# A change to a kernel

A Trainium2 kernel in raw Bass. Each change is traced through the code before it is run; then its result is given, and at the end why.

## The inputs

From the reference program:

~~~python
D_MODEL = 1024
BATCH = 1
SEQ = 1024
DEPTH = 2
N_MEM = 256
EPS = 1e-6
MLA_HEADS = 8
MLA_NOPE = 64
MLA_ROPE = 32
MLA_V = 64
MLA_Q_RANK = 256
MLA_KV_RANK = 128
ROPE_THETA = 10000.0
Q_BLOCK = 128
SSM_HEADS = 4
SSM_HEADDIM = 64
SSM_INNER = SSM_HEADS * SSM_HEADDIM
SSM_GROUPS = 2
SSM_STATE = 64
SSM_CONV = 4
SSM_CHUNK = 128
SSM_XBC = SSM_INNER + 2 * SSM_GROUPS * SSM_STATE
LRU_WIDTH = 256
LRU_BLOCKS = 4
LRU_BLOCK = LRU_WIDTH // LRU_BLOCKS
LRU_CONV = 4
LRU_C = 8.0
MEM_HEADS = 4
MEM_HEAD_DIM = D_MODEL // MEM_HEADS
D_FF = 4 * D_MODEL
MLA_OUT = MLA_HEADS * MLA_V
MIX_WIDTH = MLA_OUT + SSM_INNER + LRU_WIDTH
IN_SPLITS = (
    MLA_Q_RANK,
    MLA_KV_RANK,
    MLA_ROPE,
    SSM_INNER,
    SSM_INNER,
    SSM_GROUPS * SSM_STATE,
    SSM_GROUPS * SSM_STATE,
    SSM_HEADS,
    LRU_WIDTH,
    LRU_WIDTH,
)
D_IN_PROJ = sum(IN_SPLITS)
kernel_name = "hymba_mla_ssd_rglru_trunk"
~~~

The reference program's inputs, by name, type and shape:

~~~text
x: float32 [1, 1024, 1024]
mem: float32 [1, 256, 1024]
positions: int32 [1, 1024]
mix_norm_g: float32 [2, 1024]
w_in: float32 [2, 1024, 1700]
mla_q_norm_g: float32 [2, 256]
mla_kv_norm_g: float32 [2, 128]
mla_w_uq: float32 [2, 256, 768]
mla_w_ukv: float32 [2, 128, 1024]
mla_out_g: float32 [2, 512]
ssm_conv_w: float32 [2, 4, 512]
ssm_conv_b: float32 [2, 512]
ssm_dt_bias: float32 [2, 4]
ssm_a_log: float32 [2, 4]
ssm_d: float32 [2, 4]
ssm_norm_g: float32 [2, 256]
lru_conv_w: float32 [2, 4, 256]
lru_conv_b: float32 [2, 256]
lru_w_a: float32 [2, 4, 64, 64]
lru_b_a: float32 [2, 4, 64]
lru_w_i: float32 [2, 4, 64, 64]
lru_b_i: float32 [2, 4, 64]
lru_lambda: float32 [2, 256]
lru_out_g: float32 [2, 256]
w_out: float32 [2, 1024, 1024]
xattn_norm_g: float32 [2, 1024]
mem_norm_g: float32 [2, 1024]
w_mq: float32 [2, 1024, 1024]
w_mk: float32 [2, 1024, 1024]
w_mv: float32 [2, 1024, 1024]
w_mo: float32 [2, 1024, 1024]
mlp_norm_g: float32 [2, 1024]
w_mlp1: float32 [2, 1024, 4096]
w_mlp2: float32 [2, 4096, 1024]
final_norm_g: float32 [1024]
~~~

## The kernel

This version passes the check below. Parts that the changes do not touch are left out, as marked.

~~~python
from contextlib import ExitStack
import numpy as np
import concourse.bass as bass
from concourse import mybir
F32 = mybir.dt.float32
F32R = mybir.dt.float32r
I32 = mybir.dt.int32
BF16 = mybir.dt.bfloat16
ALU = mybir.AluOpType
ACT = mybir.ActivationFunctionType
AX = mybir.AxisListType
P = 128
DEPTH = 2
T = 1024
HT = 512
NBLK = T // P
D = 1024
DC = D // P
NMEM = 256
EPS = 1e-6
HEADS, NOPE, ROPE, DV = 8, 64, 32, 64
DQ = NOPE + ROPE
QR, KVR = 256, 128
SH, SP_, SN, SG = 4, 64, 64, 2
SI = SH * SP_
LW = 256
# ... lines 27 to 31 left out
TILE = 1024
# ... lines 33 to 36 left out
T_CQ, T_CKV, T_MISC, T_XR, T_GT, T_Z, T_XS, T_B, T_C = 0, 2, 3, 4, 6, 8, 10, 12, 13
# ... lines 38 to 94 left out
PER_LAYER = {"ld_small": 16, "raw_ready0": 448, "raw_ready1": 448, "ld_lru": 16, "ld_wv": 16, "ld_rope": 32, "ld_wh0": 64,
             "ld_wh1": 64, "ld_mem": 16, "blk_ready0": 496, "blk_ready2": 496, "blk_ready3": 496, "blk_ready1": 496,
# ... lines 97 to 114 stand in the diff
    def __call__(self, ins):
# ... lines 116 to 121 left out
def trunk(nc, xT, memT, posb, ropec, small, final_g, wt, wv, wh, lruw, outT):
    ctx = ExitStack()
    base = 16512
    K = 1024
    def at(name, offset, shape, dt=F32):
        return nc.alloc_sbuf_tensor_at(name, shape, dt, offset=base + offset, align_bytes=4)
    def sem(name):
        return ctx.enter_context(nc.semaphore(name))
    with ctx:
        A, B, RAW = 32 * K, 96 * K, 160 * K
# ... lines 132 to 134 left out
        CST = G2 + 8256
        x = at("x", 0, [P, DC, T])
        hA = at("hA", A, [P, 2, DC, T], F32R)
# ... lines 138 to 157 left out
        lr = at("lr", B + 8 * K, [P, 4, T])
# ... lines 159 to 172 left out
        ss = at("ss", G1, [P, T])
        rs = at("rs", G1 + 4 * K, [P, T])
        sq = at("sq", G1 + 8 * K, [P, T])
# ... lines 176 to 191 left out
        xprob = at("xprob", G2, [P, 2, XH, NMEM])
        ident = at("ident", CST, [P, P])
# ... lines 194 to 201 stand in the diff
        dtt = at("dtt", o, [P, NBLK, SH])
        att = sq[:, 256:256 + NBLK * SH].rearrange("p (b h) -> p b h", h=SH)
        att_l = at("att_l", o + 128, [P, NBLK, SH], F32R)
        ones_r = at("ones_r", CST + 1772, [P, 1], F32R)
# ... lines 206 to 212 stand in the diff
        rinv = at("rinv", o + 436, [P, 2, 4])
        aneg = at("aneg", o + 468, [P, SH])
        spt = at("spt", o + 484, [P, 2, 2])
        epsc = at("epsc", o + 500, [P, 1])
# ... lines 217 to 219 left out
        ps = ctx.enter_context(nc.psum_tensor("ps", [P, 8, HT], F32))
        def banks(b, n=2):
            return ps[:, b:b + n, :].rearrange("p b t -> p (b t)")
# ... lines 223 to 236 left out
        X_GROUPS = ((0, 1), (1, 2), (2, 4), (4, 6), (6, 8))
# ... lines 238 to 248 stand in the diff
        raw_ready = [sem(f"raw_ready{i}") for i in range(2)]
        raw_free = [sem(f"raw_free{i}") for i in range(2)]
        w_ready = [sem(f"w_ready{i}") for i in range(2)]
        t_ready = [sem(f"t_ready{i}") for i in range(2)]
# ... lines 253 to 260 stand in the diff
        conv_done = sem("conv_done")
        gate_ps, gate_done, lru_a, lru_v, lru_xr = (sem(n) for n in ("gate_ps", "gate_done", "lru_a", "lru_v", "lru_xr"))
        dt_ps, prep = sem("dt_ps"), sem("prep")
        v_ps, v_done = sem("v_ps"), sem("v_done")
        ip_ps, ip_a, ip_v = sem("first_qk_ps"), sem("first_qk_act"), sem("first_qk_dve")
        q_rope, k_rope, k_rot = sem("q_rope"), sem("k_rope"), sem("k_rot")
        side_ps, side_a, side_v = sem("side_ps"), sem("side_act"), sem("side_dve")
        s_ps, s_max, s_exp, pt_ps, pt_sb, o_ps = (sem(n) for n in ("s_ps", "s_max", "s_exp", "pt_ps", "pt_sb", "o_ps"))
# ... lines 269 to 276 stand in the diff
            sem(n) for n in ("xs_ps", "xs_max", "xs_exp", "xp_n", "xpt_ps", "xpt_sb", "xo_ps", "xo_hi", "xo_lo"))
# ... lines 278 to 285 left out
        SCALE = 1.0 / float(np.sqrt(DQ))
        XSCALE = 1.0 / float(np.sqrt(XD))
        N_MIX, N_CQ, N_CKV, N_LRU, N_XA, N_MLP = range(6)
# ... lines 289 to 296 left out
        def cols_of(half):
            return slice(half * HT, (half + 1) * HT)
# ... lines 299 to 301 left out
        def here(counted, n, of_layer=None):
            return n + PER_LAYER[counted.name] * (layer if of_layer is None else of_layer)
        with nc.Block() as block:
# ... lines 305 to 340 left out
            for layer in range(DEPTH):
                first_layer, last_layer = layer == 0, layer == DEPTH - 1
                @block.sync
                def _(sp):
# ... lines 345 to 388 left out
                    for c in range(1, PAIRS):
# ... lines 390 to 394 left out
                        else:
                            sp.wait_ge(side_ps, here(side_ps, SIDE_NO["K", 3] + 1))
# ... lines 397 to 403 stand in the diff
                    for n in range(3 * DC):
# ... lines 405 to 617 left out
                def _(pe):
                    def tile3(s, buf, rhs, nk=DC, col=0, width=TILE // DC, cols=T, hooks=None, order=None, part_of=None):
                        w_hi = wsp[:, s, 0, :].rearrange("p (k m) -> p k m", m=width)
                        w_lo = wsp[:, s, 1, :].rearrange("p (k m) -> p k m", m=width)
                        n = min(cols, HT)
                        last = None
                        for at_k, k in list(enumerate(order or range(nk)))[part_of or slice(None)]:
                            if hooks:
                                hooks(at_k)
                            for w, part in ((w_hi, 0), (w_hi, 1), (w_lo, 0)):
                                for half in range(cols // n):
                                    last = pe.matmul(ps[:, 2 * buf + half, 0:n], w[:, k, col:col + P],
                                                     rhs(part, k, half * n, n),
                                                     start=(at_k == 0 and w is w_hi and part == 0),
                                                     stop=(at_k == nk - 1 and w is w_lo))
                        return last
                    def pair(r, u, rhs, cols=T, hooks=None, order=None):
                        for s in range(2):
                            pe.wait_ge(w_ready[s], here(w_ready[s], r * 2 + 2))
                            pe.wait_ge(t_free[s], here(t_free[s], u + 1))
# ... lines 638 to 659 stand in the diff
                            pe.wait_ge(bc_done, here(bc_done, N_CKV + 1))
                            pe.wait_ge(ld_lru, here(ld_lru, 16))
                        for gate in range(2):
# ... lines 663 to 667 left out
                            last.then_inc(gate_ps, 1)
# ... lines 669 to 682 stand in the diff
                        pe.wait_ge(t_free[s], here(t_free[s], u + 1))
                        tile3(s, s, of(hA)).then_inc(t_ready[s], 1)
# ... lines 685 to 701 left out
                    part_of_first(0, 0, 1, h_lo).then_inc(t_ready[0], 1)
                    pe.wait_ge(w_ready[1], here(w_ready[1], 2))
                    part_of_first(1, 1, 0, None)
# ... lines 705 to 726 stand in the diff
                    lru_gates(1)
                    whole(T_XS)
                    whole(T_XS + 1)
                    pe.wait_ge(gate_done, here(gate_done, 4))
# ... lines 731 to 738 stand in the diff
                        for k in range(2):
                            last = pe.matmul(ps[:, bank, :], w[:, k, :], cq_s[:, k, half * HT:(half + 1) * HT],
# ... lines 741 to 885 left out
                    for j, src in enumerate((sq, ss, acc)):
# ... lines 887 to 903 stand in the diff
                        pe.wait_ge(mix_hi, here(mix_hi, k + 1))
                        pe.wait_ge(mix_lo, here(mix_lo, k + 1))
# ... lines 906 to 920 stand in the diff
# ... lines 921 to 951 left out
                    def memory_values(g):
# ... lines 953 to 965 left out
# ... lines 966 to 973 stand in the diff
                    pe.wait_ge(mv_done, here(mv_done, 2))
                    pe.wait_ge(xq_done, here(xq_done, DC - 1))
# ... lines 976 to 1026 left out
                    for s in range(2):
                        pe.wait_ge(w_ready[s], here(w_ready[s], R_MLP * 2 + 2))
# ... lines 1029 to 1042 stand in the diff
                            last.then_inc(t_ready[1] if half else c21_ps, 1)
                    def product(slot, bank, rhs):
# ... lines 1045 to 1102 left out
                    with pe.Fori(1, NFP - 1 if last_layer else NFP) as f:
                        pair_products(f)
# ... lines 1105 to 1126 stand in the diff
                        if n in (0, 8):
# ... lines 1128 to 1131 left out
                        elif n == 6:
# ... lines 1133 to 1146 stand in the diff
                    link.restart()
                    def softplus_a(i, v, e, l):
                        act.wait_ge(sp_v, here(sp_v, 2 * i + 1))
# ... lines 1150 to 1162 stand in the diff
                        act.activation(wsp[:, 0, 0, :], raw[:, 0, :], ACT.Copy).then_inc(w_ready[0], 1)
# ... lines 1164 to 1171 left out
                    for k in range(DC):
                        if k >= 2:
                            act.wait_ge(sq_used, here(sq_used, k - 1))
                        elif k == 0 and not first_layer:
                            act.wait_ge(u_done, here(u_done, 0))
# ... lines 1177 to 1189 stand in the diff
                    def lru_act(ch):
                        for gate in range(2):
                            act.wait_ge(gate_ps, here(gate_ps, 2 * ch + gate + 1))
                            if gate == 0 and ch:
                                act.wait_ge(lru_v, here(lru_v, 2 * ch))
                            act.activation(lr[:, gate, :], banks(4 + 2 * gate), ACT.Sigmoid,
                                           bias=g(("b_a", "b_i")[gate], ch)).then_inc(gate_done, 1)
# ... lines 1197 to 1202 left out
                    for ch in range(2):
                        act.wait_ge(t_free[ch], here(t_free[ch], 4 + 2))
                        act.activation(z_s[:, ch, :], z_s[:, ch, :], ACT.Silu).then_inc(act_done, 1)
                    lru_act(1)
                    def smooth(j):
# ... lines 1208 to 1214 stand in the diff
                    smooth(2)
                    def keep_k(c, half, bank, done):
                        cols = slice(half * HT, (half + 1) * HT)
# ... lines 1218 to 1221 left out
                    def keep_q(head, half, bank, done):
                        cols = slice(half * HT, (half + 1) * HT)
                        act.activation(qT[(head // 2) % 2][head % 2][0:NOPE, cols], ps[0:NOPE, bank, :], ACT.Copy,
                                       scale=SCALE).then_inc(done, 1)
# ... lines 1226 to 1278 left out
                    for n in range(UNITS):
# ... lines 1280 to 1286 left out
                        for kind, i in todo[1:]:
                            if kind in BY_ACT:
                                side_act(kind, i)
                    for kind, i in side_at(UNITS):
# ... lines 1291 to 1301 stand in the diff
                        if n == 2:
                            act.wait_ge(mix_lo, here(mix_lo, 4))
                        act.activation(hB[:, 0, k, :], src, ACT.Copy).then_inc(mix_hi, 1)
# ... lines 1305 to 1314 left out
                    for i in range(DC // 2):
                        residual_act(i, U_OUT, hA, "xattn_g", DC)
                        if i == 0:
                            act.wait_ge(ld_mem, here(ld_mem, 16))
                            for part, out in enumerate((rs[:, :], banks(4))):
                                act.activation(out.rearrange("p (k m) -> p k m", m=NMEM), mem_s[:, 4 * part:4 * part + 4, :],
# ... lines 1321 to 1328 stand in the diff
                        r, s = R_X + n // 2, n % 2
                        act.wait_ge(raw_ready[s], here(raw_ready[s], r * 16 + 16))
# ... lines 1331 to 1339 stand in the diff
                        if kind == "k":
                            act.wait_ge(x_done, here(x_done, n + 1))
# ... lines 1342 to 1376 left out
                    def high_sums(k, part=slice(0, 4)):
                        for n, j in list(enumerate((2, 0, 1, 3)))[part]:
# ... lines 1379 to 1387 stand in the diff
                        act.wait_ge(hm_t, here(hm_t, n))
# ... lines 1389 to 1396 left out
                    with act.Fori(1, NFP) as f:
# ... lines 1398 to 1400 left out
                        for n, (bank, k, half) in enumerate(((1, 0, 0), (2, 1, 0), (3, 1, 1), (1, 0, 1))):
                            hidden_hi(f * 4 + (n + 1), bank, k, half)
# ... lines 1403 to 1410 stand in the diff
                            act.wait_ge(x_add, here(x_add, 16 * NFP - 15 + n))
                            act.activation(fsq[:, half, m, :], x[:, m, cols_of(half)], ACT.Square).then_inc(fin_sq, 1)
# ... lines 1413 to 1416 left out
                def _(dve):
                    link = Chain(dve, chv)
                    link.restart()
                    def first_credits():
                        for s in range(2):
                            dve.sem_inc(t_free[s], 1)
                    def softplus_v(i, out, v, e, l):
                        dve.wait_ge(sp_a, here(sp_a, i + 1))
                        n = out.shape[-1]
                        at_t = sq if i else lr[:, 2, :]
                        u, w = (at_t[:, 128:128 + n], at_t[:, 192:192 + n])
                        link(dve.tensor_scalar(u, e, 1.0, None, ALU.add))
                        link(dve.tensor_scalar(w, u, -1.0, None, ALU.add))
                        link(dve.tensor_tensor(w, e, w, ALU.subtract))
                        link(dve.reciprocal(u, u))
                        link(dve.tensor_tensor(w, w, u, ALU.mult))
# ... lines 1433 to 1441 stand in the diff
                            dve.scalar_tensor_tensor(hA[:, 1, k, :], x[:, k, :], g("mix_g", k),
                                                     hA[:, 0, k, :].bitcast(F32), ALU.mult, ALU.subtract).then_inc(h_lo, 1)
# ... lines 1444 to 1457 left out
                    if first_layer:
# ... lines 1459 to 1467 left out
                        link(dve.tensor_scalar(red[:, :], red[:, :], rc[:, 2:3], None, ALU.add))
# ... lines 1469 to 1475 stand in the diff
                        dve.wait_ge(t_ready[s], here(t_ready[s], u + 1))
                        dve.tensor_tensor(out, banks(2 * (s if buf is None else buf)), rs[:, :], ALU.mult)\
# ... lines 1478 to 1511 left out
                    dve.sem_inc(k_rot, 1)
                    for ch in range(2):
# ... lines 1514 to 1526 stand in the diff
                    def lru_dve(ch):
                        r_, i_, a_, d_ = (lr[:, j, :] for j in range(4))
# ... lines 1529 to 1547 left out
                    def ssm_conv(j):
                        dst = (xs_s[:, 0, :], xs_s[:, 1, :], b_s[:, :], c_s[:, :])[j]
                        conv(T_XS + j, dst, [g("ssm_cw", 4 * j + k) for k in range(4)], g("ssm_cb", j))
                    ssm_conv(0)
# ... lines 1552 to 1558 stand in the diff
                    ssm_conv(1)
                    softplus_v(1, dtt[:, :, :].rearrange("p b h -> p (b h)"), v, e, l)
                    link(dve.tensor_tensor(att[:, :, :], dtt[:, :, :],
                                           aneg[:, :].unsqueeze(1).to_broadcast([P, NBLK, SH]), ALU.mult))
# ... lines 1563 to 1569 stand in the diff
                    dve.sem_inc(prep, 1)
                    ssm_conv(2)
                    ssm_conv(3)
                    def rotate_q(head, half, bank, done):
                        cols = slice(half * HT, (half + 1) * HT)
# ... lines 1575 to 1652 left out
                    dve.wait_ge(y_done, here(y_done, 2 * PAIRS))
                    for n in range(2):
# ... lines 1655 to 1667 stand in the diff
                    for n in range(2):
                        dve.wait_ge(mix_hi, here(mix_hi, 3 + n))
# ... lines 1670 to 1693 left out
                    for i in range(DC // 2):
                        residual(i, U_OUT, hA, "xattn_g", DC)
                        if i == 0:
                            dve.wait_ge(mem_sq, here(mem_sq, 2))
                            link(dve.tensor_tensor(rs[:, :], rs[:, :], banks(4), ALU.add))
# ... lines 1699 to 1717 stand in the diff
                        dve.tensor_tensor(xq[:, c, :], banks(2 * (c % 2)), rs[:, :], ALU.mult).then_inc(xq_done, 1)
# ... lines 1719 to 1753 left out
                    def sum_of(k, n):
# ... lines 1755 to 1759 left out
                        elif n >= 2:
                            dve.wait_ge(tv, here(tv, 4 * k + n))
# ... lines 1762 to 1768 stand in the diff
                    def hidden(bank, half):
# ... lines 1770 to 1775 left out
                    def accumulate(n, units, place=unit2):
                        m, half, bank = place(n)
# ... lines 1778 to 1854 left out
                    def scale(half, m):
# ... lines 1856 to 1879 stand in the diff
# ... lines 1880 to 1954 left out
~~~

## The check

Each version is built for the chip and then run in the instruction-level simulator with its race detector on. The run must end, and the outputs must be finite and agree with the reference within bounds. A version can fail by a data race, a semaphore race, a deadlock, NaN or inf, wrong values, a read of memory that it has not written, or a refusal by the build. The simulator fills memory that was never written with NaN and refuses most reads of bytes that still belong to an earlier tile.

## Change 1, to the kernel above

~~~diff
--- before.py
+++ after.py
@@ -97,18 +97,18 @@
              "raw_free0": 29, "raw_free1": 29, "w_ready0": 56, "w_ready1": 56, "m_cz": 17, "q_rope": 8, "m_aU": 16, "m_z": 8,
              "y_acc": 8, "y_sq": 6, "sum_lo": 16, "op_ready0": 92, "blk_free0": 31, "op_ready1": 92, "blk_free2": 31,
              "op_ready2": 92, "blk_free3": 31, "op_ready3": 62, "blk_free1": 31, "op_sum": 60, "t_ready0": 16,
-             "t_ready1": 16, "col_ready": 6, "bc_ready": 6, "gate_ps": 4, "dt_ps": 1, "first_qk_ps": 6, "v_ps": 8,
-             "s_ps": 64, "side_ps": 66, "pt_ps": 96, "o_ps": 16, "mix_col": 1, "mix_bc": 3, "x_done": 24, "xs_ps": 8,
+             "t_ready1": 16, "mean_ps": 6, "gate_ps": 4, "dt_ps": 1, "first_qk_ps": 6, "v_ps": 8,
+             "s_ps": 64, "side_ps": 66, "pt_ps": 96, "o_ps": 16, "mix_col": 3, "x_done": 24, "xs_ps": 8,
              "xpt_ps": 8, "xo_ps": 16, "c21_ps": 1, "u_done": 256, "p_done": 105, "h_hi": 24, "sq_ready": 24,
-             "softplus_a": 2, "root_ready": 6, "bc_done": 6, "act_done": 8, "gate_done": 4, "lru_a": 4, "first_qk_act": 8,
-             "k_rope": 4, "v_done": 8, "s_exp": 64, "side_act": 42, "pt_sb": 96, "mix_hi": 8, "mix_root": 1, "mg_hi": 1,
+             "softplus_a": 2, "norm_done": 3, "bc_done": 6, "act_done": 8, "gate_done": 4, "lru_a": 4, "first_qk_act": 8,
+             "k_rope": 4, "v_done": 8, "s_exp": 64, "side_act": 42, "pt_sb": 96, "mix_hi": 8, "mix_rstd": 3, "mg_hi": 1,
              "xk_done": 8, "mv_done": 2, "xs_exp": 8, "xpt_sb": 8, "xo_hi": 16, "sum_y": 4, "sum_hi": 16, "hm_sq": 64,
              "hm_hi": 64, "p1_kept": 15, "t_free0": 16, "t_free1": 16, "h_lo": 24, "sq_used": 24, "sum_ready": 6,
-             "softplus_v": 3, "rcol_ready": 6, "k_rot": 1, "conv_done": 6, "lru_xr": 2, "lru_v": 4, "prep": 1,
+             "softplus_v": 3, "k_rot": 1, "conv_done": 6, "lru_xr": 2, "lru_v": 4, "prep": 1,
              "first_qk_dve": 4, "s_max": 64, "side_dve": 36, "m_ce": 8, "m_sw": 8, "m_xd": 8, "r_inv": 8, "m_st": 8,
-             "y_done": 8, "mix_sum": 2, "mix_lo": 8, "mix_rcol": 1, "mix_n": 6, "mg_v": 1, "mg_lo": 1, "xq_done": 8,
+             "y_done": 8, "mix_sum": 2, "mix_lo": 8, "mix_n": 6, "mg_v": 1, "mg_lo": 1, "xq_done": 8,
              "xs_max": 8, "xp_n": 8, "xo_lo": 16, "sum_v": 16, "hm_t": 64, "hm_lo": 64, "x_add": 256, "c_add": 105,
-             "mem_sq": 2, "mem_sum": 1, "mem_col": 1, "mem_root": 1, "mem_rcol": 1, "mem_bc": 1}
+             "mem_sq": 2, "mem_sum": 1, "mem_col": 1, "mem_rstd": 1}
 class Chain:
     def __init__(self, eng, sem):
         self.eng, self.sem, self.n = eng, sem, 0
@@ -194,8 +194,6 @@
         tri_le = at("tri_le", CST + 512, [P, P])
         tri_gt = at("tri_gt", B + 16 * K, [P, P])
         tri_gt_r = at("tri_gt_r", CST + 1024, [P, P], F32R)
-        root3 = at("root3", CST + 1536, [P, 3 * NBLK])
-        rcol3 = at("rcol3", CST + 1632, [P, 3 * NBLK])
         state = at("state", CST + 2048, [P, 2, SP_])
         sm = at("sm", CST + 2560, [P, NSM])
         o = CST + 2560 + 4 * NSM
@@ -206,7 +204,6 @@
         ones = at("ones", o + 256, [P, 1])
         c8 = at("c8", o + 260, [P, 2, 2])
         root = at("root", o + 276, [P, 8])
-        rcol = at("rcol", o + 308, [P, 8])
         mx = at("mx", o + 340, [P, 2, 4])
         nmx = at("nmx", o + 372, [P, 2, 4])
         rsum = at("rsum", o + 404, [P, 2, 4])
@@ -238,11 +235,9 @@
         x_group = (0, 1, 2, 2, 3, 3, 4, 4)
         fsq = at("fsq", A, [P, 2, DC, HT])
         fsum = at("fsum", A + 32 * K, [P, 2, HT])
-        fin_ld, fin_sq, fin_add, fin_col, fin_root, fin_rcol, fin_bc, fin_out, fin_st = (
-            sem(n) for n in ("fin_ld", "fin_sq", "fin_add", "fin_col", "fin_root", "fin_rcol", "fin_bc", "fin_out",
-                             "fin_st"))
-        mem_sq, mem_sum, mem_col, mem_root, mem_rcol, mem_bc = (
-            sem(n) for n in ("mem_sq", "mem_sum", "mem_col", "mem_root", "mem_rcol", "mem_bc"))
+        fin_ld, fin_sq, fin_add, fin_col, fin_rstd, fin_out, fin_st = (
+            sem(n) for n in ("fin_ld", "fin_sq", "fin_add", "fin_col", "fin_rstd", "fin_out", "fin_st"))
+        mem_sq, mem_sum, mem_col, mem_rstd = (sem(n) for n in ("mem_sq", "mem_sum", "mem_col", "mem_rstd"))
         ld_small, ld_wv, ld_lru, ld_rope, ld_mem = (
             sem(n) for n in ("ld_small", "ld_wv", "ld_lru", "ld_rope", "ld_mem"))
         ld_wh = [sem(f"ld_wh{i}") for i in range(2)]
@@ -253,8 +248,8 @@
         t_free = [sem(f"t_free{i}") for i in range(2)]
         chv, cha = sem("chain_v"), sem("chain_a")
         h_hi, h_lo = sem("h_hi"), sem("h_lo")
-        sum_ready, col_ready, root_ready, rcol_ready, bc_ready, bc_done = (
-            sem(n) for n in ("sum_ready", "col_ready", "root_ready", "rcol_ready", "bc_ready", "bc_done"))
+        sum_ready, mean_ps, norm_done, bc_done = (
+            sem(n) for n in ("sum_ready", "mean_ps", "norm_done", "bc_done"))
         sq_ready, sq_used = sem("sq_ready"), sem("sq_used")
         sp_a, sp_v = sem("softplus_a"), sem("softplus_v")
         act_done = sem("act_done")
@@ -269,8 +264,8 @@
         r_inv, y_done, y_sq, y_acc = sem("r_inv"), sem("y_done"), sem("y_sq"), sem("y_acc")
         m_aU, m_cz, m_ce, m_sw, m_xd, m_st, m_z = (
             sem(n) for n in ("m_aU", "m_cz", "m_ce", "m_sw", "m_xd", "m_st", "m_z"))
-        mix_sum, mix_col, mix_root, mix_rcol, mix_bc, mix_n, mix_hi, mix_lo = (
-            sem(n) for n in ("mix_sum", "mix_col", "mix_root", "mix_rcol", "mix_bc", "mix_n", "mix_hi", "mix_lo"))
+        mix_sum, mix_col, mix_rstd, mix_n, mix_hi, mix_lo = (
+            sem(n) for n in ("mix_sum", "mix_col", "mix_rstd", "mix_n", "mix_hi", "mix_lo"))
         mg_v, mg_hi, mg_lo = sem("mg_v"), sem("mg_hi"), sem("mg_lo")
         x_done, xq_done, xk_done, mv_done = (sem(n) for n in ("x_done", "xq_done", "xk_done", "mv_done"))
         xs_ps, xs_max, xs_exp, xp_n, xpt_ps, xpt_sb, xo_ps, xo_hi, xo_lo = (
@@ -397,7 +392,7 @@
                         load_heads(c)
                     sp.wait_ge(o_ps, here(o_ps, 2 * PAIRS * 2))
                     load_pair(R_OUT, 2 * R_OUT)
-                    sp.wait_ge(mix_col, here(mix_col, 1))
+                    sp.wait_ge(mix_col, here(mix_col, 3))
                     sp.dma_start(mem_s[:, :, :], memT).then_inc(ld_mem, 16)
                     with sp.Fori(R_OUT + 1, R_X) as i:
                         load_pair(i, 2 * i)
@@ -638,22 +633,12 @@
                             tile3(s, s, rhs, cols=cols, hooks=hooks if s == 0 else None, order=order).then_inc(t_ready[s], 1)
                     def of(h):
                         return lambda part, k, c, n: h[:, part, k, c:c + n]
-                    def sum_cols(i, src, bank=7):
+                    def means(i, src, bank):
                         pe.wait_ge(sum_ready, here(sum_ready, i + 1))
-                        for b in range(NBLK):
-                            last = pe.matmul(ps[:, bank, b:b + 1], src[:, b * P:(b + 1) * P], ones[:, 0:1],
+                        for half in range(2):
+                            last = pe.matmul(ps[:, bank + half, :], ones[:, 0:1].to_broadcast([P, P]), src[:, cols_of(half)],
                                              start=True, stop=True)
-                        last.then_inc(col_ready, 1)
-                    def spread(i, bank=4, cols=rcol):
-                        pe.wait_ge(rcol_ready, here(rcol_ready, i + 1))
-                        for b in range(NBLK):
-                            last = pe.matmul(ps[:, bank + b // 4, (b % 4) * P:(b % 4 + 1) * P],
-                                             cols[:, b:b + 1].to_broadcast([P, P]), ident[:, :], start=True, stop=True)
-                        last.then_inc(bc_ready, 1)
-                    def stats(i, src):
-                        pe.wait_ge(bc_done, here(bc_done, i))
-                        sum_cols(i, src)
-                        spread(i)
+                        last.then_inc(mean_ps, 1)
                     def lru_gates(ch):
                         pe.wait_ge(lru_xr, here(lru_xr, ch + 1))
                         if ch == 0:
@@ -669,14 +654,6 @@
                     def chunk_ready(k):
                         pe.wait_ge(h_hi, here(h_hi, k + 1))
                         pe.wait_ge(h_lo, here(h_lo, k + 1))
-                    def halves(n, buf, between, free=None):
-                        s, u = n % 2, n // 2
-                        pe.wait_ge(w_ready[s], here(w_ready[s], u * 2 + 2))
-                        if buf < 2:
-                            pe.wait_ge(t_free[s], here(t_free[s], u + 1))
-                        tile3(s, buf, of(hA), part_of=slice(0, 4))
-                        between()
-                        tile3(s, buf, of(hA), part_of=slice(4, 8)).then_inc(t_ready[s], 1)
                     def whole(n):
                         s, u = n % 2, n // 2
                         pe.wait_ge(w_ready[s], here(w_ready[s], u * 2 + 2))
@@ -705,22 +682,17 @@
                     part_of_first(1, 0, 1, None).then_inc(t_ready[1], 1)
                     pe.wait_ge(w_ready[0], here(w_ready[0], 4))
                     tile3(0, 2, of(hA), part_of=slice(0, 4))
-                    sum_cols(N_MIX, ss)
-                    tile3(0, 2, of(hA), part_of=slice(4, 6))
-                    spread(N_MIX, bank=6)
-                    tile3(0, 2, of(hA), part_of=slice(6, 8)).then_inc(t_ready[0], 1)
+                    means(N_MIX, ss, 6)
+                    tile3(0, 2, of(hA), part_of=slice(4, 8)).then_inc(t_ready[0], 1)
                     whole(T_MISC)
                     whole(T_XR)
                     whole(T_XR + 1)
                     whole(T_GT)
                     pe.wait_ge(bc_done, here(bc_done, N_MIX + 1))
-                    sum_cols(N_CQ, sq)
-                    sum_cols(N_CKV, lr[:, 1, :], bank=6)
-                    def spread_ranks():
-                        spread(N_CQ)
-                        spread(N_CKV, bank=6, cols=rcol3)
                     pe.wait_ge(t_free[0], here(t_free[0], T_CKV // 2 + 2))
-                    halves(T_GT + 1, 1, spread_ranks)
+                    means(N_CQ, sq, 4)
+                    means(N_CKV, lr[:, 1, :], 6)
+                    whole(T_GT + 1)
                     lru_gates(0)
                     whole(T_Z)
                     whole(T_Z + 1)
@@ -731,8 +703,8 @@
                     for b in range(NBLK):
                         last = pe.transpose(ps[:, 6, b * 32:(b + 1) * 32], ss[0:32, b * P:(b + 1) * P], ident[0:32, 0:32])
                     last.then_inc(dt_ps, 1)
-                    sum_cols(N_LRU, sq)
-                    halves(T_B, 0, lambda: spread(N_LRU))
+                    means(N_LRU, sq, 4)
+                    whole(T_B)
                     whole(T_C)
                     def project_q(head, half, bank):
                         w = wh_s[(head // 2) % 2][:, (head % 2) * 2 * P:(head % 2 + 1) * 2 * P].rearrange("p (k c) -> p k c", k=2)
@@ -887,17 +859,10 @@
                         pe.wait_ge(mix_sum, here(mix_sum, min(j + 1, 2)))
                         if j == 2:
                             pe.wait_ge(y_acc, here(y_acc, 2 * PAIRS))
-                        for b in range(NBLK):
-                            last = pe.matmul(ps[:, 7, j * NBLK + b:j * NBLK + b + 1], src[:, b * P:(b + 1) * P], ones[:, 0:1],
+                        for half in range(2):
+                            last = pe.matmul(ps[:, 2 * j + half, :], ones[:, 0:1].to_broadcast([P, P]), src[:, cols_of(half)],
                                              start=True, stop=True)
-                    last.then_inc(mix_col, 1)
-                    pe.wait_ge(mix_rcol, here(mix_rcol, 1))
-                    for j in range(3):
-                        for b in range(NBLK):
-                            last = pe.matmul(ps[:, 2 * j + b // 4, (b % 4) * P:(b % 4 + 1) * P],
-                                             rcol3[:, j * NBLK + b:j * NBLK + b + 1].to_broadcast([P, P]), ident[:, :],
-                                             start=True, stop=True)
-                        last.then_inc(mix_bc, 1)
+                        last.then_inc(mix_col, 1)
                     pe.wait_ge(mix_n, here(mix_n, 2))
                     mix_order = (6, 7, 4, 5, 0, 1, 2, 3)
                     def mixed(k):
@@ -906,15 +871,9 @@
                     pair(R_OUT, U_OUT, of(hB), hooks=mixed, order=mix_order)
                     pair(R_OUT + 1, U_OUT + 1, of(hB))
                     pe.wait_ge(mem_sum, here(mem_sum, 1))
-                    for b in range(2):
-                        last = pe.matmul(ps[:, 6, b:b + 1], rs[:, b * P:(b + 1) * P], ones[:, 0:1], start=True, stop=True)
-                    last.then_inc(mem_col, 1)
+                    pe.matmul(ps[:, 6, 0:NMEM], ones[:, 0:1].to_broadcast([P, P]), rs[:, 0:NMEM],
+                              start=True, stop=True).then_inc(mem_col, 1)
                     pair(R_OUT + 2, U_OUT + 2, of(hB))
-                    pe.wait_ge(mem_rcol, here(mem_rcol, 1))
-                    for b in range(2):
-                        last = pe.matmul(ps[:, 7, b * P:(b + 1) * P], rcol[:, b:b + 1].to_broadcast([P, P]), ident[:, :],
-                                         start=True, stop=True)
-                    last.then_inc(mem_bc, 1)
                     pair(R_OUT + 3, U_OUT + 3, of(hB))
                     def query_chunk_ready(k):
                         pe.wait_ge(h_hi, here(h_hi, DC + k + 1))
@@ -966,8 +925,9 @@
                         last.then_inc(x_done, 1)
                     for n, (kind, c) in enumerate(X_TILES):
                         if n == 2:
-                            stats(N_XA, ss)
+                            means(N_XA, ss, 6)
                             pe.wait_ge(mg_lo, here(mg_lo, 1))
+                        elif n == 3:
                             pe.wait_ge(bc_done, here(bc_done, N_XA + 1))
                         {"q": queries, "k": memory_keys, "v": memory_values}[kind](c)
                     pe.wait_ge(xk_done, here(xk_done, DC))
@@ -1029,14 +989,12 @@
                         pe.wait_ge(t_free[s], here(t_free[s], U_MLP + 1))
                         if s == 0:
                             tile3(0, 0, of(hB), hooks=mlp_chunk_ready, part_of=slice(0, 7))
-                            sum_cols(N_MLP, ss)
+                            means(N_MLP, ss, 4)
                             tile3(0, 0, of(hB), hooks=mlp_chunk_ready, part_of=slice(7, 8)).then_inc(t_ready[0], 1)
                             continue
                         w = wsp[:, s, :, :].rearrange("p a (k m) -> p a k m", m=P)
                         for half in range(2):
                             for k in range(DC):
-                                if half == 0 and k == 4:
-                                    spread(N_MLP)
                                 for part, a in ((0, 0), (0, 1), (1, 0)):
                                     last = pe.matmul(ps[:, 2 + half, :], w[:, part, k, :], hB[:, a, k, cols_of(half)],
                                                      start=(k == 0 and part == 0 and a == 0), stop=(k == DC - 1 and part == 1))
@@ -1105,22 +1063,15 @@
                         pair_units(f)
                     if not last_layer:
                         return
-                    def fin_cols(half):
-                        for b in range(4):
-                            cols = slice(b * P, (b + 1) * P)
-                            last = pe.matmul(ps[:, 2 + half, b:b + 1], fsum[:, half, cols], ones[:, 0:1],
-                                             start=True, stop=not half)
-                            if half:
-                                last = pe.matmul(ps[:, 2 + half, b:b + 1], fsq[:, half, DC - 1, cols], ones[:, 0:1],
-                                                 start=False, stop=True)
+                    def fin_means(half):
+                        pe.wait_ge(fin_add, DC - 1 if not half else 2 * DC - 3)
+                        last = pe.matmul(ps[:, half, :], ones[:, 0:1].to_broadcast([P, P]), fsum[:, half, :],
+                                         start=True, stop=not half)
+                        if half:
+                            pe.wait_ge(fin_sq, 2 * DC)
+                            last = pe.matmul(ps[:, half, :], ones[:, 0:1].to_broadcast([P, P]), fsq[:, half, DC - 1, :],
+                                             start=False, stop=True)
                         last.then_inc(fin_col, 1)
-                    def fin_spread(half):
-                        pe.wait_ge(fin_rcol, half + 1)
-                        for b in range(4):
-                            n = 4 * half + b
-                            last = pe.matmul(ps[:, half, b * P:(b + 1) * P], rcol[:, n:n + 1].to_broadcast([P, P]),
-                                             ident[:, :], start=True, stop=True)
-                        last.then_inc(fin_bc, 1)
                     f = NFP - 1
                     pair_products(f)
                     for n in range(16):
@@ -1133,14 +1084,8 @@
                             pe.wait_ge(op_ready[3], here(op_ready[3], f * 4 + 2))
                         second_unit(n, last_unit2)
                         if n == 12:
-                            pe.wait_ge(fin_add, DC - 1)
-                            fin_cols(0)
-                        elif n == 14:
-                            fin_spread(0)
-                    pe.wait_ge(fin_add, 2 * DC - 3)
-                    pe.wait_ge(fin_sq, 2 * DC)
-                    fin_cols(1)
-                    fin_spread(1)
+                            fin_means(0)
+                    fin_means(1)
                 @block.scalar
                 def _(act):
                     link = Chain(act, cha)
@@ -1150,13 +1095,12 @@
                         link(act.activation(e, v, ACT.Abs))
                         link(act.activation(e, e, ACT.Exp, scale=-1.0))
                         act.activation(l, e, ACT.Ln, bias=ones[:, 0:1]).then_inc(sp_a, 1)
-                    def root_of(i, width, out=root[:, :], bank=7):
-                        act.wait_ge(col_ready, here(col_ready, i + 1))
-                        act.activation(out, ps[:, bank, 0:NBLK], ACT.Sqrt, bias=epsc[:, 0:1], scale=1.0 / width)\
-                            .then_inc(root_ready, 1)
-                    def keep_rstd(i, bank=4):
-                        act.wait_ge(bc_ready, here(bc_ready, i + 1))
-                        act.activation(rs[:, :], banks(bank), ACT.Copy).then_inc(bc_done, 1)
+                    def rstd(out, sums, width):
+                        link(act.activation(sums, sums, ACT.Ln, bias=epsc[:, 0:1], scale=1.0 / width))
+                        return act.activation(out, sums, ACT.Exp, scale=-0.5)
+                    def rstd_of(i, width, bank, out=None):
+                        act.wait_ge(mean_ps, here(mean_ps, i + 1))
+                        return rstd(banks(bank) if out is None else out, banks(bank), width)
                     act.wait_ge(ld_small, here(ld_small, 16))
                     if first_layer:
                         act.wait_ge(raw_ready[0], 16)
@@ -1177,13 +1121,12 @@
                         act.activation((sq, rs)[k % 2][:, :], x[:, k, :], ACT.Square).then_inc(sq_ready, 1)
                     link(act.activation(aneg[:, :], g("a_log", 0, SH), ACT.Exp))
                     softplus_a(0, spt[:, 0, :], spt[:, 1, :], c8[:, 0, :])
-                    root_of(N_MIX, D)
-                    keep_rstd(N_MIX, bank=6)
+                    rstd_of(N_MIX, D, 6, rs[:, :]).then_inc(bc_done, 1)
                     if first_layer:
                         act.wait_ge(red_done, 1)
                         act.activation(tab[:, :], red[:, :], ACT.Sin).then_inc(tab_done, 1)
-                    root_of(N_CQ, QR)
-                    root_of(N_CKV, KVR, out=root3[:, 0:NBLK], bank=6)
+                    rstd_of(N_CQ, QR, 4).then_inc(norm_done, 1)
+                    rstd_of(N_CKV, KVR, 6).then_inc(norm_done, 1)
                     for ch in range(2):
                         act.wait_ge(t_free[ch], here(t_free[ch], 3 + 2))
                         act.activation(gt_s[:, ch, :], gt_s[:, ch, :], ACT.Gelu_apprx_tanh).then_inc(act_done, 1)
@@ -1208,7 +1151,7 @@
                         dst = (xs_s[:, 0, :], xs_s[:, 1, :], b_s[:, :], c_s[:, :])[j]
                         act.wait_ge(conv_done, here(conv_done, 3 + j))
                         act.activation(dst, dst, ACT.Silu).then_inc(act_done, 1)
-                    root_of(N_LRU, LW)
+                    rstd_of(N_LRU, LW, 4).then_inc(norm_done, 1)
                     smooth(0)
                     softplus_a(1, sq[:, 0:32], sq[:, 32:64], sq[:, 64:96])
                     smooth(1)
@@ -1291,11 +1234,9 @@
                         side_act(kind, i)
                     for n in range(2):
                         act.activation(hB[:, 0, 6 + n, :], gt_s[:, n, :], ACT.Copy).then_inc(mix_hi, 1)
-                    act.wait_ge(mix_col, here(mix_col, 1))
-                    act.activation(root3[:, 0:2 * NBLK], ps[:, 7, 0:2 * NBLK], ACT.Sqrt, bias=epsc[:, 0:1],
-                                   scale=1.0 / (SI // SG))
-                    act.activation(root3[:, 2 * NBLK:], ps[:, 7, 2 * NBLK:3 * NBLK], ACT.Sqrt, bias=epsc[:, 0:1],
-                                   scale=1.0 / (HEADS * DV)).then_inc(mix_root, 1)
+                    for j, width in enumerate((SI // SG, SI // SG, HEADS * DV)):
+                        act.wait_ge(mix_col, here(mix_col, j + 1))
+                        rstd(banks(2 * j), banks(2 * j), width).then_inc(mix_rstd, 1)
                     for n, (k, src) in enumerate(((4, z_s[:, 0, :]), (5, z_s[:, 1, :]), (0, y_mla[:, 0, :]),
                                                   (1, y_mla[:, 1, :]), (2, y_mla[:, 2, :]), (3, y_mla[:, 3, :]))):
                         act.wait_ge(mix_n, here(mix_n, n + 1))
@@ -1321,8 +1262,7 @@
                                                ACT.Square).then_inc(mem_sq, 1)
                         elif i == 1:
                             act.wait_ge(mem_col, here(mem_col, 1))
-                            act.activation(root[:, 0:2], ps[:, 6, 0:2], ACT.Sqrt, bias=epsc[:, 0:1], scale=1.0 / D)\
-                                .then_inc(mem_root, 1)
+                            rstd(ps[:, 6, 0:NMEM], ps[:, 6, 0:NMEM], D).then_inc(mem_rstd, 1)
                     act.wait_ge(mg_v, here(mg_v, 1))
                     act.activation(memg[:, 0, :, :], mem_s[:, :, :], ACT.Copy).then_inc(mg_hi, 1)
                     def high(n):
@@ -1331,9 +1271,8 @@
                         act.wait_ge(x_done, here(x_done, n - 1))
                         act.activation(wsp[:, s, 0, :], raw[:, s, :], ACT.Copy).then_inc(w_ready[s], 1)
                     high(2)
-                    root_of(N_XA, D)
                     high(3)
-                    keep_rstd(N_XA)
+                    rstd_of(N_XA, D, 6, rs[:, :]).then_inc(bc_done, 1)
                     for n, (kind, c) in enumerate(X_TILES):
                         if 2 <= n < len(X_TILES) - 2:
                             high(n + 2)
@@ -1379,9 +1318,8 @@
                             act.wait_ge(tv, here(tv, 4 * k + n + 1))
                             act.activation(hT[:, j, 0, k, :], hTf[:, j, 1, k, :], ACT.Copy).then_inc(thi, 1)
                     high_sums(0)
-                    root_of(N_MLP, D)
+                    rstd_of(N_MLP, D, 4, rs[:, :]).then_inc(bc_done, 1)
                     high_sums(1)
-                    keep_rstd(N_MLP)
                     high_sums(2, slice(0, 2))
                     def hidden_hi(n, bank, k, half):
                         t = ps[:, bank, :]
@@ -1403,8 +1341,7 @@
                     if last_layer:
                         def fin_roots(half):
                             act.wait_ge(fin_col, half + 1)
-                            act.activation(root[:, 4 * half:4 * half + 4], ps[:, 2 + half, 0:4], ACT.Sqrt, bias=epsc[:, 0:1],
-                                           scale=1.0 / D).then_inc(fin_root, 1)
+                            rstd(ps[:, half, :], ps[:, half, :], D).then_inc(fin_rstd, 1)
                         act.wait_ge(p_done, here(p_done, 7 * NFP - 7))
                         for n in range(16):
                             m, half, _ = last_unit2(n)
@@ -1433,9 +1370,6 @@
                         link(dve.tensor_tensor(w, w, l, ALU.add))
                         link(dve.scalar_tensor_tensor(out, v, 0.0, w, ALU.max, ALU.add))
                         return out
-                    def rcol_of(i, out=rcol[:, :], of=root[:, :]):
-                        dve.wait_ge(root_ready, here(root_ready, i + 1))
-                        dve.reciprocal(out, of).then_inc(rcol_ready, 1)
                     def mix_lows(of_layer, chunks):
                         for k in chunks:
                             dve.wait_ge(h_hi, here(h_hi, k + 1, of_layer))
@@ -1469,7 +1403,6 @@
                         link(dve.tensor_scalar(red[:, :], red[:, :], 3.1415925, -3.1415925, ALU.min, ALU.max))
                         dve.sem_inc(red_done, 1)
                     link(dve.memset(stage[:, 0:3], 0.0))
-                    rcol_of(N_MIX)
                     dve.wait_ge(bc_done, here(bc_done, N_MIX + 1))
                     def take(t, out, buf=None):
                         s, u = t % 2, t // 2
@@ -1514,13 +1447,11 @@
                         conv(T_XR + ch, xr_s[:, ch, :], [g("lru_cw", 4 * ch + k) for k in range(4)], g("lru_cb", ch))
                         dve.sem_inc(lru_xr, 1)
                     take(T_GT, gt_s[:, 0, :])
-                    rcol_of(N_CQ)
-                    rcol_of(N_CKV, out=rcol3[:, 0:NBLK], of=root3[:, 0:NBLK])
-                    dve.wait_ge(bc_ready, here(bc_ready, N_CQ + 1))
+                    dve.wait_ge(norm_done, here(norm_done, 1))
                     for k in range(2):
                         last = dve.scalar_tensor_tensor(cq_s[:, k, :], cq_s[:, k, :], g("q_g", k), banks(4), ALU.mult, ALU.mult)
                     last.then_inc(bc_done, 1)
-                    dve.wait_ge(bc_ready, here(bc_ready, N_CKV + 1))
+                    dve.wait_ge(norm_done, here(norm_done, 2))
                     dve.scalar_tensor_tensor(ckv_s[:, :], ckv_s[:, :], g("kv_g"), banks(6), ALU.mult, ALU.mult)\
                         .then_inc(bc_done, 1)
                     take(T_GT + 1, gt_s[:, 1, :])
@@ -1552,7 +1483,6 @@
                     dve.wait_ge(dt_ps, here(dt_ps, 1))
                     v, e, l = (sq[:, 32 * j:32 * j + 32] for j in range(3))
                     v3 = v.rearrange("p (b h) -> p b h", h=SH)
-                    rcol_of(N_LRU)
                     link(dve.tensor_tensor(v3, ps[:, 6, 0:256].rearrange("p (b c) -> p b c", c=32)[:, :, 0:SH],
                                            g("dt_b", 0, SH).unsqueeze(1).to_broadcast([P, NBLK, SH]), ALU.add))
                     dve.sem_inc(sp_v, 1)
@@ -1563,7 +1493,7 @@
                     link(dve.tensor_copy(att_h[:, :, :], att[:, :, :]))
                     link(dve.tensor_tensor(att_l[:, :, :], att[:, :, :], att_h[:, :, :].bitcast(F32), ALU.subtract))
                     link(dve.memset(state[:, :, :], 0.0))
-                    dve.wait_ge(bc_ready, here(bc_ready, N_LRU + 1))
+                    dve.wait_ge(norm_done, here(norm_done, 3))
                     for ch in range(2):
                         last = dve.scalar_tensor_tensor(gt_s[:, ch, :], gt_s[:, ch, :], g("lru_g", ch), banks(4), ALU.mult, ALU.mult)
                     last.then_inc(bc_done, 1)
@@ -1655,13 +1585,11 @@
                         dve.wait_ge(mix_hi, here(mix_hi, n + 1))
                         dve.tensor_tensor(hB[:, 1, 6 + n, :], gt_s[:, n, :], hB[:, 0, 6 + n, :].bitcast(F32),
                                           ALU.subtract).then_inc(mix_lo, 1)
-                    dve.wait_ge(mix_root, here(mix_root, 1))
-                    dve.reciprocal(rcol3[:, :], root3[:, :]).then_inc(mix_rcol, 1)
                     for n in range(2):
-                        dve.wait_ge(mix_bc, here(mix_bc, n + 1))
+                        dve.wait_ge(mix_rstd, here(mix_rstd, n + 1))
                         dve.scalar_tensor_tensor(z_s[:, n, :], z_s[:, n, :], g("ssm_g", n), banks(2 * n), ALU.mult, ALU.mult)\
                             .then_inc(mix_n, 1)
-                    dve.wait_ge(mix_bc, here(mix_bc, 3))
+                    dve.wait_ge(mix_rstd, here(mix_rstd, 3))
                     for n in range(2):
                         dve.scalar_tensor_tensor(y_mla[:, n, :], y_mla[:, n, :], g("mla_g", n), banks(4), ALU.mult, ALU.mult)\
                             .then_inc(mix_n, 1)
@@ -1699,19 +1627,15 @@
                             link(dve.tensor_tensor(rs[:, 0:HT], rs[:, 0:HT], rs[:, HT:T], ALU.add))
                             dve.tensor_tensor(rs[:, 0:NMEM], rs[:, 0:NMEM], rs[:, NMEM:HT], ALU.add).then_inc(mem_sum, 1)
                         elif i == 1:
-                            dve.wait_ge(mem_root, here(mem_root, 1))
-                            dve.reciprocal(rcol[:, 0:2], root[:, 0:2]).then_inc(mem_rcol, 1)
-                        elif i == 2:
-                            dve.wait_ge(mem_bc, here(mem_bc, 1))
+                            dve.wait_ge(mem_rstd, here(mem_rstd, 1))
                             for k in range(DC):
                                 ins = dve.scalar_tensor_tensor(mem_s[:, k, :], mem_s[:, k, :], g("mem_g", k),
-                                                               ps[:, 7, 0:NMEM], ALU.mult, ALU.mult)
+                                                               ps[:, 6, 0:NMEM], ALU.mult, ALU.mult)
                             ins.then_inc(mg_v, 1)
                     dve.sem_inc(sum_ready, 1)
                     dve.wait_ge(mg_hi, here(mg_hi, 1))
                     dve.tensor_tensor(memg[:, 1, :, :], mem_s[:, :, :], memg[:, 0, :, :].bitcast(F32), ALU.subtract)\
                         .then_inc(mg_lo, 1)
-                    rcol_of(N_XA)
                     dve.wait_ge(bc_done, here(bc_done, N_XA + 1))
                     for c in range(DC):
                         dve.wait_ge(x_done, here(x_done, X_NO["q", c] + 1))
@@ -1762,7 +1686,6 @@
                         dve.scalar_tensor_tensor(t, x[:, a, b * HT:(b + 1) * HT], g("mlp_g", a), c, ALU.mult, op).then_inc(tv, 1)
                     for n in range(8):
                         sum_of(n // 4, n % 4)
-                    rcol_of(N_MLP)
                     sum_of(2, 0)
                     sum_of(2, 1)
                     dve.wait_ge(bc_done, here(bc_done, N_MLP + 1))
@@ -1856,24 +1779,18 @@
                         out = x[:, m, cols_of(half)]
                         dve.scalar_tensor_tensor(out, out, fin_g[:, m:m + 1], ps[:, half, :], ALU.mult, ALU.mult)\
                             .then_inc(fin_out, 1)
-                    def fin_rstd(half):
-                        dve.wait_ge(fin_root, half + 1)
-                        dve.reciprocal(rcol[:, 4 * half:4 * half + 4], root[:, 4 * half:4 * half + 4]).then_inc(fin_rcol, 1)
                     dve.wait_ge(fin_ld, 16)
                     for n in range(16):
                         accumulate(n, f * 16 + (n + 1), last_unit2)
                         if n == 0:
                             hidden_lo(f * 4 + 4, 1, 0, 1)
-                        elif n == 13:
-                            fin_rstd(0)
-                    dve.wait_ge(fin_bc, 1)
+                    dve.wait_ge(fin_rstd, 1)
                     for m in range(4):
                         scale(0, m)
-                    fin_rstd(1)
                     for m in range(4, 7):
                         scale(0, m)
                     scale(0, 7)
-                    dve.wait_ge(fin_bc, 2)
+                    dve.wait_ge(fin_rstd, 2)
                     for m in range(DC):
                         scale(1, m)
 def _columns(v):
~~~

### Trace

1. Inventory of the diff.
- `PER_LAYER` and the semaphore declarations: `col_ready`, `root_ready`, `rcol_ready` and `bc_ready` become `mean_ps` (6) and `norm_done` (3). `mix_col` becomes 3, `mix_rstd` is 3, `mem_rstd` is 1. The `fin_*` set shrinks to `fin_col` and `fin_rstd`.
- Buffers `root3`, `rcol3` and `rcol` are gone.
- SP: `mem_s` load waits for `mix_col` 3.
- PE: `means(i, src, bank)` writes two banks with a broadcast `ones` stationary operand. `sum_cols`, `spread`, `stats` and `halves` are removed. The N_MIX, N_CQ, N_CKV, N_LRU, mix, memory, N_XA, N_MLP and final call sites change.
- ACT: `rstd` does Ln in place in PSUM, then Exp with scale -0.5. `root_of` and `keep_rstd` are removed.
- DVE: `rcol_of` and the other reciprocals into `rcol` and `rcol3` are removed. Waits become `norm_done`, `mix_rstd`, `mem_rstd` and `fin_rstd`.

2. Is the arithmetic right? The stationary `ones[:, 0:1].to_broadcast([P, P])` is K=128, M=128. The moving `src[:, cols_of(half)]` is 512 fp32 columns, so each output is one 2 KiB bank. Every output partition gets sum over p of ones[p] * src[p, t]. `exp(-0.5 * ln(sum/width + eps))` is 1/sqrt. The old column form used the same `ones`, so the scale is unchanged whatever constant `ones` holds.

3. Operand legality: ACT reads and writes fp32 PSUM, which the PSUM page of the Trainium skill allows. The Ln and Exp pair is joined by `link(...)`, the same-engine chain. DVE's `scalar_tensor_tensor(... banks(4) ...)` has one PSUM tensor input. These close.

4. Counts: `mean_ps` is incremented for N_MIX, N_CQ, N_CKV, N_LRU, N_XA and N_MLP, values 1..6, matching 6. `norm_done` gets CQ, CKV and LRU, which is 3. `bc_done` gets ACT for MIX, DVE for CQ, CKV and LRU, and ACT for XA and MLP, which is 6. `mix_col` and `mix_rstd` get three each.

5. N_MIX: `tile3(0, 2, ...)` holds banks 4 and 5 open, while `means(N_MIX, ss, 6)` uses banks 6 and 7. The group in 4 and 5 is not cleared by `first_mm` in other banks. ACT writes `rs` after `mean_ps` 1, and DVE waits `bc_done` 1 before using `rs` and before anything later on its queue. The `ss` read is therefore finished too.

6. N_CQ and N_CKV: PE waits `bc_done` 1 (banks 6 and 7 were read) and `t_free[0]` at T_CKV//2+2 = 3 (banks 4 and 5 taken) before `means(N_CQ, sq, 4)` and `means(N_CKV, lr[:, 1, :], 6)`. `whole(T_GT + 1)` is s=1, banks 2 and 3. `lru_gates(0)` waits `bc_done` N_CKV+1 before it reuses 4..7. DVE's removed `rcol_of` pair is replaced at the same place by `norm_done` 1 and 2, which imply that PE has finished with `sq` and `lr[:, 1, :]`. These close.

7. N_LRU. PE in order: `gate_done` 4, transposes into bank 6, `last.then_inc(dt_ps, 1)`, then `means(N_LRU, sq, 4)`, which reads all of `sq[:, 0:1024]`. Banks: gates are drained by `gate_done` 4, the transposes use bank 6, and the means use 4 and 5. No bank is shared with DVE's bank 6 read.

8. The removed block on DVE here is `rcol_of(N_LRU)`. It carried `dve.wait_ge(root_ready, N_LRU+1)`. That meant ACT's root was done, hence `col_ready` 4, hence PE's reads of `sq` were done. What stood directly after it?
`v, e, l = (sq[:, 32 * j:32 * j + 32] for j in range(3))`
`link(dve.tensor_tensor(v3, ps[:, 6, 0:256]...))`
`v3` is a view of `sq[:, 0:32]`, so this instruction writes bytes that `means(N_LRU, sq, 4)` reads in its first half, columns 0..511.

9. Does anything else order the two? DVE's last wait before the write is now `dve.wait_ge(dt_ps, here(dt_ps, 1))`. PE increments `dt_ps` on the last transpose, issued before the means matmuls. Completion of that transpose says nothing about later matmuls. `sum_ready` runs the other way, from the producer of `sq` to PE. `ssm_conv(0)` waits on `t_ready` of T_XS, which PE raised even earlier. The new `norm_done` 3 wait stands after `softplus_v(1, ...)`, the `att` products and the `state` memset, far after the write.

10. Could ACT's order help? ACT runs `rstd_of(N_LRU, LW, 4)`, which waits `mean_ps` 4, then `smooth(0)`, then `softplus_a(1, sq[:, 0:32], sq[:, 32:64], ...)`. ACT's own writes to `sq[:, 32:96]` are therefore after the matmuls. DVE's softplus steps wait on `sp_a` and are covered. Only the first DVE write, `v3`, is bare, and it precedes `dve.sem_inc(sp_v, 1)`. On timing, the two fp32 matmuls of 512 columns start right as `dt_ps` rises, so an overlap is also likely in practice. No semaphore path leads from the matmul read to the write. This is an unordered write after read in SBUF, in layer 0 already.

11. Mix means: `for j, src in enumerate((sq, ss, acc))` now writes banks 2j and 2j+1 with only `mix_sum` (and `y_acc` for j=2) waited for inside the loop. Formerly bank 7 took the sums, and banks 0..5 were written only after `mix_rcol`. Whether earlier readers of banks 0..3 are covered depends on lines left out, so this stays a possible second hazard.

12. Memory: bank 6 columns 0..255 are written after `mem_sum`. ACT's rstd precedes DVE's read under `mem_rstd`. PE raises `mem_col` between pairs 1 and 2, and DVE asks at i == 1, so there is no cycle.

13. N_XA: ACT's `high(3)` needs `x_done` 2, already given before n == 2. PE's `bc_done` wait moves to n == 3; ACT needs nothing from tile 2 to reach rstd. The banks of tile 2 are left out. N_MLP uses 4 and 5, as the old spread did. Final: `fin_means(0)` writes bank 0 at n == 12, earlier than n == 14; `last_unit2`'s banks are left out.

14. Weighing: no deadlock or bad count appears in the printed lines. The race on `sq[:, 0:32]` exists on every schedule, since no path orders it, and it comes early in layer 0. The mix bank question is later and only possible. Wrong sums for the LRU norm might follow from the same overlap, but the race detector should report the conflict first. The forecast is a data race between PE's `means(N_LRU, sq, 4)` and DVE's write of `v3`.

Verdict before the run: it fails with a data race (chance of passing: 4 in 100).

### Result

The version failed with a data race.

~~~text
RaceCondition: Single-core race (core 0)
WRITE(sq_94) without proper synchronization with prior op READ(sq_94) which is PE instruction #599, but this WRITE is only synchronized with PE instructions through #598.
Prior Instruction I-1782 :  PE Matmult wait:S[sum_ready]>=4 out=[dt.float32@ps_set+2048:[[4096, 128], [1, 512]]] in=[dt.float32@sq_94_set:[[1024, 128], [1, 512]], dt.float32@ones_125_set:[[1, 128], [0, 128]]] start_tensor_calc=True stop_tensor_calc=True tile_size=(128, 128) tile_position=(0, 0) 
Current Instruction I-6588 : DVE TensorTensor wait:S[dt_ps]>=1 out=[dt.float32@sq_94_set:[[1024, 128], [1, 32]]] in=[dt.float32@ps_set+3072:[[4096, 128], [32, 8], [1, 4]], dt.float32@sm_121_set+81:[[89, 128], [0, 8], [1, 4]]] op=AluOpType.add  update:S[chain_v]++1
~~~

## Trying a fix

Steps 8 to 10 found it: PE #599 is the first half of `means(N_LRU, sq, 4)`, I-6588 the `v3` write holding only `dt_ps`, through #598. DVE must wait for the fourth `mean_ps` where `rcol_of(N_LRU)` stood; delaying `dt_ps` would blur its meaning.

~~~diff
--- before.py
+++ after.py
@@ -1484,4 +1484,5 @@
                     v, e, l = (sq[:, 32 * j:32 * j + 32] for j in range(3))
                     v3 = v.rearrange("p (b h) -> p b h", h=SH)
+                    dve.wait_ge(mean_ps, here(mean_ps, N_LRU + 1))
                     link(dve.tensor_tensor(v3, ps[:, 6, 0:256].rearrange("p (b c) -> p b c", c=32)[:, :, 0:SH],
                                            g("dt_b", 0, SH).unsqueeze(1).to_broadcast([P, NBLK, SH]), ALU.add))
~~~

`mean_ps` reaches N_LRU + 1 on the second half's matmul, so both reads of `sq` precede the `v3` write. The removed `root_ready` wait stood here and asked for a later event, so no cycle is expected, and no count changes because a wait adds no increment. The remaining risk is a later fault that this race hid: the mix means in banks 0 to 3, or the earlier final means in bank 0, whose neighbouring readers are partly left out. Chance of passing: 80 in 100.

The patched version passed the check.

The run confirms that ordering the `v3` write behind `mean_ps` is enough in the simulator; the patched version was not run on a chip. The patch cures the fault and keeps the change whole. The `dt` bias add again comes after the LRU sums, as it did before change 1. Moving the existing `norm_done` 3 wait ahead of the write would order it too, but later, after ACT's Exp.

## Why change 1 failed

An increment on an earlier PE instruction does not cover a later one: this rule comes from the code and the message. Before change 1, the wait on `root_ready` inside `rcol_of(N_LRU)`, reached through ACT's wait on `col_ready`, protected the write. The Trainium skill's architecture overview calls unsynced access from two engines a real hazard, so on a chip the LRU sums could take softplus input; not run.

The trace in hindsight. The forecast was right, and steps 8 and 9 decided it. Two slips did not touch the forecast: the `v, e, l = ...` line that step 8 places after `rcol_of(N_LRU)` stood before it and emits no instruction, and the `fin_*` set of step 1 also keeps `fin_ld`, `fin_sq`, `fin_add`, `fin_out` and `fin_st`. Step 9's statement about what `ssm_conv(0)` waits for rests on the left-out body of `conv`; the message's "only synchronized with PE instructions through #598" settles that nothing there helped. Step 11 left a doubt about the mix sums, whose matmuls now write banks 0 to 5. The patched version keeps those lines and no race was reported in the simulator; the earlier readers' waits remain in left-out code. The bank doubts of step 13 stand likewise, in lines the patched version keeps.

To carry over. When a change deletes a small cross-engine step such as a reciprocal, list what its wait also proved, and check every later access that leaned on it, on that engine or on one that waits for its later increments, such as a write into a buffer another engine was reading or writing, or a read of what another engine was writing.
